# A change to a kernel

A Trainium2 kernel in raw Bass. Each change is traced through the code before it is run; then its result is given, and at the end why.

## The inputs

From the reference program:

~~~python
D_MODEL = 1024
BATCH = 1
SEQ = 512
DEPTH = 2
N_MIXERS = 4
HEAD_DIM = 64
ROPE_THETA = 10000.0
NORM_EPS = 1e-6
PLE_DIM = 256
Q_BLOCK = 128
NEG_INF = -1e30
DIFF_HEADS = D_MODEL // (2 * HEAD_DIM)
DIFF_VDIM = 2 * HEAD_DIM
DIFF_IN = 4 * DIFF_HEADS * HEAD_DIM + DIFF_HEADS * DIFF_VDIM
DIFF_OUT = DIFF_HEADS * DIFF_VDIM
DIFF_LAMBDA_STD = 0.1
NSA_HEADS = D_MODEL // HEAD_DIM
NSA_GROUPS = 4
NSA_CMP_LEN = 32
NSA_CMP_STRIDE = 16
NSA_CMP_HIDDEN = 128
NSA_SLC_BLOCK = 64
NSA_TOPN = 16
NSA_N_LOCAL = 2
NSA_WINDOW = 512
NSA_Q_CHUNK = 16
NSA_FORCE_BONUS = 1e4
NSA_IN = NSA_HEADS * HEAD_DIM + 6 * NSA_GROUPS * HEAD_DIM + 3 * NSA_HEADS
NSA_OUT = NSA_HEADS * HEAD_DIM
MOBA_HEADS = D_MODEL // HEAD_DIM
MOBA_BLOCK = 256
MOBA_TOPK = 3
MOBA_Q_CHUNK = 8
MOBA_IN = 3 * MOBA_HEADS * HEAD_DIM
MOBA_OUT = MOBA_HEADS * HEAD_DIM
DIL_PATTERNS = ((128, 1), (512, 4), (2048, 16))
DIL_HEADS = 8
DIL_Q_BLOCK = 64
DIL_IN = len(DIL_PATTERNS) * 3 * DIL_HEADS * HEAD_DIM
~~~

The reference program's inputs, by name, type and shape:

~~~text
x: float32 [1, 512, 1024]
p: float32 [2, 1, 512, 256]
positions: int32 [1, 512]
norm_gains: float32 [2, 4, 1024]
ple_norm_g: float32 [2, 1024]
ple_gate_w: float32 [2, 1024, 1024]
ple_proj_w: float32 [2, 256, 1024]
ffn_w_up: float32 [2, 1024, 5632]
ffn_conv_w: float32 [2, 3, 5632]
ffn_conv_b: float32 [2, 5632]
ffn_w_down: float32 [2, 2816, 1024]
diff_w_in: float32 [1, 1024, 3072]
diff_w_out: float32 [1, 1024, 1024]
diff_lam_q1: float32 [1, 64]
diff_lam_k1: float32 [1, 64]
diff_lam_q2: float32 [1, 64]
diff_lam_k2: float32 [1, 64]
diff_subln_g: float32 [1, 128]
nsa_w_in: float32 [1, 1024, 2608]
nsa_w_out: float32 [1, 1024, 1024]
nsa_ck_pos: float32 [1, 32, 64]
nsa_ck_w1: float32 [1, 32, 64, 128]
nsa_ck_w2: float32 [1, 128, 64]
nsa_cv_pos: float32 [1, 32, 64]
nsa_cv_w1: float32 [1, 32, 64, 128]
nsa_cv_w2: float32 [1, 128, 64]
moba_w_in: float32 [0, 1024, 3072]
moba_w_out: float32 [0, 1024, 1024]
dil_w_in: float32 [0, 1024, 4608]
dil_w_out: float32 [0, 512, 1024]
~~~

## The kernel

This version passes the check below. Parts that the changes do not touch are left out, as marked.

~~~python
from contextlib import ExitStack, contextmanager
import math
import numpy as np
import concourse.bass as bass
import concourse.mybir as mybir
F32 = mybir.dt.float32
F32R = mybir.dt.float32r
BF16 = mybir.dt.bfloat16
I32 = mybir.dt.int32
ALU = mybir.AluOpType
ACT = mybir.ActivationFunctionType
AX = mybir.AxisListType
P = 128
SEQ = 512
D = 1024
TT = SEQ // P
KT = D // P
HEAD = 64
HALF = D // 2
LAYERS = 2
EPS = 1e-6
# ... lines 22 to 27 stand in the diff
GHEADS = D // HEAD // GROUPS
CMP_LEN = 32
CMP_STRIDE = 16
N_CMP = (SEQ - CMP_LEN) // CMP_STRIDE + 1
N_PAD = 32
CMP_HIDDEN = 128
FF = 2816
# ... lines 35 to 41 stand in the diff
                  ("gate0a", 4), ("ple0", 2), ("gate0b", 4),
                  ("cmp", GROUPS), ("branch", 1), ("group", 4 * GROUPS), ("out1", 8), ("up1", 2 * FT),
                  ("down1", FT), ("gate1a", 4), ("ple1", 2), ("gate1b", 4)):
    PLAN[_name] = _at
    _at += _n
UNITS = _at
# ... lines 48 to 56 left out
class Chain:
    def __init__(self, engine, sem):
        self.engine, self.sem, self.base, self.n = engine, sem, 0, 0
    def step(self, ins):
        ins.then_inc(self.sem, 1)
        self.n += 1
    def link(self, ins):
        self.step(ins)
        self.engine.wait_ge(self.sem, self.base + self.n)
    @contextmanager
    def loop(self, start, end, per):
        before = self.base + self.n
        with self.engine.Fori(start, end) as i:
            self.base, self.n = before + per * (i - start), 0
            yield i
            assert self.n == per, (self.n, per)
        self.base, self.n = before + per * (end - start), 0
def trunk(nc, x_in, w_in, const_in, gain_in, conv_in, subln_in, lam_in, pos_in, pT_in, w1_in,
          cpos_in, w2_in, out):
    ctx = ExitStack()
    with ctx:
        def sb(name, shape, dt=F32, on=ctx):
            return on.enter_context(nc.sbuf_tensor(name, shape, dt))
        x = sb("x", [P, TT, D])
        nT_hi = sb("nT_hi", [P, KT, SEQ], F32R)
        nT_lo = sb("nT_lo", [P, KT, SEQ], F32R)
# ... lines 83 to 103 left out
        junk = sb("junk", [P, D], BF16)
        y0 = sb("y0", [P, TT, HALF])
        mx = sb("mx", [P, TT, 2])
# ... lines 107 to 113 stand in the diff
            with ExitStack() as on:
                return [sb(*part, on=on) for part in parts]
# ... lines 116 to 118 left out
        (V, oT0_hi, oT0_lo, qT0, qT1, kT0, kT1, sh, t1, t2, pr, amix, pT, o_raw, o_nrm, o_sq) = overlay(
            ("V", [P, TT, D], F32), ("oT0_hi", [P, KT, SEQ], F32R), ("oT0_lo", [P, KT, SEQ], F32R),
            ("qT0", [P, SEQ], F32), ("qT1", [P, SEQ], F32), ("kT0", [P, SEQ], F32), ("kT1", [P, SEQ], F32),
            ("sh", [P, SEQ], F32), ("t1", [P, SEQ], F32), ("t2", [P, SEQ], F32),
            ("pr", [P, 2, 2, SEQ], F32), ("amix", [P, 2, SEQ], F32), ("pT", [P, 2, SEQ], F32),
            ("o_raw", [P, TT, P], F32), ("o_nrm", [P, TT, P], F32), ("o_sq", [P, TT, P], F32))
# ... lines 125 to 132 left out
        (oT1_hi, oT1_lo, kcmp, Vblk, gates, w1, zb, hid_k, hid_v, cpos, w2, ksh, kt1, kt2, kr) = overlay(
# ... lines 134 to 136 left out
            ("ksh", [HEAD, SEQ], F32), ("kt1", [HEAD, SEQ], F32), ("kt2", [HEAD, SEQ], F32),
            ("kr", [HEAD, SEQ], F32))
        (_, _, _, _, _, cm, Vg, vT, KK, Qa0, Qa1, Qx0, Qx1, gsh, gt1, gt2, gp, gpT, sc, pc, pcT, oc,
# ... lines 140 to 146 stand in the diff
            ("sc", [P, TT, GHEADS, N_PAD], F32), ("pc", [P, TT, GHEADS, N_PAD], F32),
# ... lines 148 to 168 stand in the diff
        """.split()
        S = {n: ctx.enter_context(nc.semaphore(n)) for n in names}
        block = ctx.enter_context(nc.Block())
        def tok(t):
            return slice(t * P, (t + 1) * P)
        @block.sync
        def _(sp):
# ... lines 176 to 190 left out
                sp.wait_ge(S["x_updated"], 4 * (3 * LAYERS - 1) + t + 1)
                sp.dma_start(out[:, t, :], x[:, t, :]).then_inc(S["out_done"], 16)
# ... lines 193 to 207 stand in the diff
            link = chain.link
            def signal(ins, name, value):
                ins.then_inc(S[name], 1)
                act.wait_ge(S[name], value)
            def w_high(u, i=0, per=0):
                if u >= UNITS:
                    return
                if u >= RING:
                    act.wait_ge(S["units_done"], u + 1 - RING + per * i)
                act.wait_ge(S[f"w_in{u % RAW}"], 16 * (u // RAW + 1) + 16 * (per // RAW) * i)
                act.activation(w_hi[u % RING][:, :], w_raw[u % RAW][:, :], ACT.Copy).then_inc(S["w_hi_done"], 1)
# ... lines 219 to 239 left out
            def output_norm(r, phase, name, n, q):
# ... lines 241 to 243 left out
                for t in range(TT):
                    act.wait_ge(S["y0_done"], 4 * r + t + 1)
                    link(act.activation(junk[:, 0:HALF], y0[:, t, :], ACT.Square, accum_out=yss[:, 0, t:t + 1]))
                    link(act.activation(yst[:, 0, t:t + 1], yss[:, 0, t:t + 1], ACT.Identity, bias=eps[:, :],
                                        scale=1.0 / D))
# ... lines 249 to 269 left out
            def mlp(layer, name):
                U = PLAN[name]
                def pair(i, p, peeled):
# ... lines 273 to 277 left out
                    def affine(v, dst, bank):
                        act.wait_ge(S["units_done"], U + 2 * j + v + 1)
                        f = j + v * FT
                        signal(act.activation(dst, bank[:, :], ACT.Identity, bias=conv[:, bass.ds(4 * f + 3, 1)],
                                              scale=conv[:, bass.ds(4 * f + 2, 1)]),
# ... lines 283 to 369 left out
            def exps(h, qt):
                for c in range(2):
                    act.wait_ge(S["negmax_done"], 4 * h + qt + 1)
                    if not (isinstance(h, int) and h == 0 and qt < 2):
                        act.wait_ge(S["mix_done"], 4 * h + qt - 1)
# ... lines 375 to 382 left out
            def p_turned(h, qt):
                act.wait_ge(S["mixT_done"], 4 * h + qt + 1)
                if not (isinstance(h, int) and h == 0 and qt < 2):
# ... lines 386 to 391 stand in the diff
                                      ACT.Identity, scale=subg[:, :]), "oThi_done", h + 1)
            def head(h, p, first=False, last=False, i=0, per=0, u=0):
                parity[0] = p
# ... lines 395 to 407 stand in the diff
                p_turned(h, 3)
            UH = PLAN["qk"] + RING
            w_high(UH)
# ... lines 411 to 420 stand in the diff
            gains(2, 1)
            mlp(0, "up0")
# ... lines 423 to 432 left out
            act.wait_ge(S["units_done"], PLAN["branch"] + 1)
# ... lines 434 to 442 left out
            for h in range(GHEADS):
                signal(act.activation(Vblk[32 * h:32 * h + 32, :, HEAD * h:HEAD * h + HEAD],
# ... lines 445 to 450 stand in the diff
                def gexps(h, qt):
                    n = (qt + 1) * P
                    for c in range(2):
                        act.wait_ge(S["gnegmax_done"], step(h, qt) + 1)
                        if not (first and h == 0 and qt < 2):
                            act.wait_ge(S["gT_done"], 2 * step(h, qt) - 2)
# ... lines 457 to 460 left out
                def gp_turned(h, qt):
                    n = (qt + 1) * P
                    act.wait_ge(S["gT_done"], 2 * step(h, qt) + 1)
                    if not (first and h == 0 and qt < 2):
# ... lines 465 to 504 stand in the diff
            output_norm(3, 4, "down1", FT, 5)
            embed(1, None, 5)
        @block.vector
        def _(dve):
            chain = Chain(dve, S["chain_dve"])
            link = chain.link
            def signal(ins, name, value):
                ins.then_inc(S[name], 1)
                dve.wait_ge(S[name], value)
# ... lines 514 to 529 left out
            def output_norm(r, phase, name, n, q):
                U = PLAN[name]
                dve.wait_ge(S["units_done"], U + n // 2)
# ... lines 533 to 553 left out
            def rope(bank, dst, name, value, rows=slice(0, P), tmp=None):
                s_, a_, b_ = tmp
                chain.step(dve.tensor_tensor(a_, bank[rows, :], cosT[rows, :], ALU.mult))
                link(dve.stream_shuffle(s_, bank[rows, :], [(n + 16) % 32 for n in range(32)]))
                link(dve.tensor_tensor(b_, s_, sinT[rows, :], ALU.mult))
                signal(dve.tensor_tensor(dst, a_, b_, ALU.add), name, value)
            def mlp(layer, name):
                U = PLAN[name]
                del U
                def pair(i, p):
                    j = 2 * i + p
                    def taps(v, dst, bank):
# ... lines 566 to 569 left out
                        last = dve.scalar_tensor_tensor(dst[:, 2:SEQ], bank[:, 0:SEQ - 2], conv[:, bass.ds(4 * f, 1)],
# ... lines 571 to 656 left out
            for half in range(2):
                dve.wait_ge(S["units_done"], PLAN["v"] + 4 * (half + 1))
                for t in range(TT):
                    signal(dve.tensor_copy(V[:, t, half * HALF:(half + 1) * HALF], (A, B)[half][t][:, :]), "v_done",
# ... lines 661 to 669 stand in the diff
                dve.wait_ge(S["probs_done"], 8 * h + 2 * qt + 2)
                link(dve.tensor_scalar(st1[:, 0:1], sums[:, p, qt, 1:2], 1e-30, None, ALU.max))
                link(dve.reciprocal(st1[:, 1:2], st1[:, 0:1]))
                link(dve.scalar_tensor_tensor(st1[:, 2:3], sums[:, p, qt, 0:1], neg_lam[:, :], st1[:, 1:2],
                                              ALU.mult, ALU.mult))
                if not (isinstance(h, int) and h == 0 and qt < 2):
                    dve.wait_ge(S["mixT_done"], 4 * h + qt - 1)
                signal(dve.scalar_tensor_tensor(amix[:, qt % 2, 0:n], pr[:, qt % 2, 1, 0:n], st1[:, 2:3],
# ... lines 678 to 705 stand in the diff
                signal(dve.scalar_tensor_tensor(
                    oT0_lo[:, bass.ds(h, 1), :].rearrange("p a n -> p (a n)"), A[2][:, :], subg[:, :],
                    oT0_hi[:, bass.ds(h, 1), :].rearrange("p a n -> p (a n)").bitcast(F32), ALU.mult, ALU.subtract),
                    "oTlo_done", h + 1)
            def head_rope(h, p, k):
                dve.wait_ge(S["units_done"], PLAN["qk"] + 2 * h + k + 1)
                rope(A[k], (qT, kT)[k][p][:, :], "rope_done", 2 * h + k + 1, tmp=(sh[:, :], t1[:, :], t2[:, :]))
            def head(h, p, first=False, last=False):
# ... lines 714 to 729 stand in the diff
                if not last:
                    head_rope(h + 1, 1 - p, 1)
# ... lines 732 to 738 stand in the diff
            o_variance(DIFF_HEADS - 1, 1)
            o_normed(DIFF_HEADS - 1)
# ... lines 741 to 749 left out
            for g in range(GROUPS):
                dve.wait_ge(S["units_done"], PLAN["cmp"] + g + 1)
# ... lines 752 to 756 left out
                for rows, src in ((keys, kr), (values, A[g])):
                    for m in range(CMP_LEN // CMP_STRIDE):
                        win = (src[:, :] if rows is keys else src[rows, :]).rearrange("p (n l) -> p n l", l=CMP_STRIDE)
                        ls = slice(m * CMP_STRIDE, (m + 1) * CMP_STRIDE)
                        signal(dve.tensor_tensor(
                            zb[rows, g, :, ls], win[:, m:m + N_CMP, :],
                            cpos[rows, ls].unsqueeze(1).broadcast_to([HEAD, N_CMP, CMP_STRIDE]), ALU.add),
# ... lines 764 to 845 stand in the diff
            embed(1, None, 5)
        @block.tensor
        def _(pe):
            def weights(u, u0=None):
                pe.wait_ge(S["w_lo_done"], u)
            def transpose(dst, src):
                return pe.matmul(dst, src, ident[:, :], start=True, stop=True, is_transpose=True)
# ... lines 853 to 860 left out
            def features(bank, slot, rhs_hi, rhs_lo, part=None, n_k=KT):
                steps = [(k, pas) for k in range(n_k) for pas in range(3)]
                if part is not None:
                    steps = steps[8 * part:8 * part + 8]
                for k, pas in steps:
                    w = (w_hi, w_hi, w_lo)[pas][slot]
                    r = (rhs_hi, rhs_lo, rhs_hi)[pas]
                    m = pe.matmul(bank[:, :], w[:, k * P:(k + 1) * P], r[:, k, :], start=(k, pas) == (0, 0),
                                  stop=(k, pas) == (n_k - 1, 2))
                return m
# ... lines 871 to 911 left out
            def mlp(layer, name, q):
                U = PLAN[name]
                pe.wait_ge(S["nlo_done"], 8 * q + 8)
                def pair(i, p, peeled):
# ... lines 916 to 969 left out
            def scores(h, p, qt):
# ... lines 971 to 977 left out
                for c in range(2):
                    pe.matmul(B[2 * (qt % 2) + c][:, n - P:n], ident_b[:, :], causal_b[:, :], start=False,
                              stop=True).then_inc(S["scores_done"], 1)
            def turn_mix(h, qt):
                pe.wait_ge(S["mix_done"], 4 * h + qt + 1)
                if not (isinstance(h, int) and h == 0 and qt == 0):
                    pe.wait_ge(S["pT_done"], 4 * h + qt)
                for kb in range(qt + 1):
                    m = transpose(A[2][:, kb * P:(kb + 1) * P], amix[:, qt % 2, kb * P:(kb + 1) * P])
                m.then_inc(S["mixT_done"], 1)
            def values(h, qt):
                pe.wait_ge(S["pT_done"], 4 * h + qt + 1)
                if qt == 0 and not (isinstance(h, int) and h == 0):
                    pe.wait_ge(S["oraw_done"], h)
# ... lines 992 to 994 left out
                m.then_inc(S["pv_done"], 1)
            def turn_o(h):
                pe.wait_ge(S["onrm_done"], h + 1)
                for t in range(TT):
                    m = transpose(A[2][:, tok(t)], o_nrm[:, t, :])
                m.then_inc(S["oT_done"], 1)
            def head(h, p, first=False, last=False):
# ... lines 1002 to 1005 left out
                pe.wait_ge(S["rope_done"], 2 * h + 2)
                scores(h, p, 0)
                scores(h, p, 1)
                proj(0)
                turn_mix(h, 0)
# ... lines 1011 to 1023 stand in the diff
                turn_mix(h, 3)
                values(h, 3)
# ... lines 1026 to 1035 left out
            pe.wait_ge(S["oTlo_done"], DIFF_HEADS)
# ... lines 1037 to 1042 left out
            for g in range(GROUPS):
                weights(U + g + 1)
                features(A[g], (U + g) % RING, nT_hi, nT_lo).then_inc(S["units_done"], 1)
# ... lines 1046 to 1055 left out
            m.then_inc(S["units_done"], 1)
            pe.wait_ge(S["cmpw_in"], 48)
            pe.wait_ge(S["zb_done"], 4 * GROUPS)
# ... lines 1059 to 1067 left out
                      stop=True).then_inc(S["kv_done"], 1)
            for g in range(GROUPS):
                m = pe.matmul(B[3][0:N_PAD, P + HEAD * g:P + HEAD * g + HEAD], hid_v[:, g, :], w2[:, 1, :],
# ... lines 1071 to 1106 stand in the diff
                        pass
                    else:
                        pe.wait_ge(S["gprobs_done"], 2 * step(h, qt) - 2)
# ... lines 1110 to 1116 left out
                def gturn(h, qt):
                    pe.wait_ge(S["gprobs_done"], 2 * step(h, qt) + 2)
                    if not (first and h == 0 and qt == 0):
                        pe.wait_ge(S["gpTa_done"], step(h, qt))
                        pe.wait_ge(S["gpTv_done"], step(h, qt))
                    for c in range(2):
                        for kb in range(qt + 1):
                            m = transpose(A[2 + c][:, kb * P:(kb + 1) * P], gp[:, qt % 2, c, kb * P:(kb + 1) * P])
                        m.then_inc(S["gT_done"], 1)
# ... lines 1126 to 1164 stand in the diff
            embed(1, None, 5)
def by_features(w):
    k, n = w.shape
# ... lines 1168 to 1174 left out
def pack(i):
# ... lines 1176 to 1186 left out
    pair = lambda a, b, g: np.concatenate([part[a][:, g * HEAD:(g + 1) * HEAD], part[b][:, g * HEAD:(g + 1) * HEAD]], 1)
# ... lines 1188 to 1203 left out
def constants():
# ... lines 1205 to 1212 left out
    last = np.arange(N_PAD) * CMP_STRIDE + CMP_LEN - 1
# ... lines 1214 to 1246 left out
~~~

## The check

Each version is built for the chip and then run in the instruction-level simulator with its race detector on. The run must end, and the outputs must be finite and agree with the reference within bounds. A version can fail by a data race, a semaphore race, a deadlock, NaN or inf, wrong values, a read of memory that it has not written, or a refusal by the build. The simulator fills memory that was never written with NaN and refuses most reads of bytes that still belong to an earlier tile.

## Change 1, to the kernel above

~~~diff
--- before.py
+++ after.py
@@ -22,6 +22,7 @@
 SCALE = HEAD ** -0.5
 MASKED = -1e30
 THETA = 10000.0
+NEWTON = 3
 DIFF_HEADS = D // (2 * HEAD)
 LAMBDA_INIT = 0.8 - 0.6 * math.exp(-0.3 * 0)
 GROUPS = 4
@@ -35,7 +36,6 @@
 FT = FF // P
 PLE = 256
 RING = 4
-NEWTON = 3
 RAW = 2
 PLAN, _at = {}, 0
 for _name, _n in (("v", 8), ("qk", 2 * DIFF_HEADS), ("out0", 8), ("up0", 2 * FT), ("down0", FT),
@@ -107,7 +107,8 @@
         nm = sb("nm", [P, TT, 2])
         sums = sb("sums", [P, 2, TT, 2])
         st1 = sb("st1", [P, 4])
-        osum = sb("osum", [P, 4, TT])
+        osum = sb("osum", [P, 3, TT])
+        coef = sb("coef", [P, 2, TT])
         st2 = sb("st2", [P, 2, TT, 2])
         cst = sb("cst", [P, 3, TT * GHEADS])
         def overlay(*parts):
@@ -140,7 +141,7 @@
          og, opair) = overlay(
             *[("again_" + n, s, d) for n, s, d in keep1],
             ("cm", [P, 2, TT * N_PAD], F32),
-            ("Vg", [P, TT, P], F32), ("vT", [P, SEQ], F32), ("KK", [P, SEQ], F32),
+            ("Vg", [P, TT, P + HEAD], F32), ("vT", [P, SEQ], F32), ("KK", [P, SEQ], F32),
             ("Qa0", [P, SEQ], F32), ("Qa1", [P, SEQ], F32), ("Qx0", [P, SEQ], F32), ("Qx1", [P, SEQ], F32),
             ("gsh", [P, SEQ], F32), ("gt1", [P, SEQ], F32), ("gt2", [P, SEQ], F32),
             ("gp", [P, 2, 2, SEQ], F32), ("gpT", [P, 2, 2, SEQ], F32),
@@ -148,21 +149,22 @@
             ("pcT", [P, TT, P], F32), ("oc", [P, TT, GHEADS, HEAD], F32),
             ("og", [P, TT, P], F32), ("opair", [P, TT, P], F32))
         Qa, Qx = [Qa0, Qa1], [Qx0, Qx1]
-        PS = [ctx.enter_context(nc.psum_tensor(f"bank{i}", [P, 512], F32)) for i in range(8)]
-        A, B = PS[:4], PS[4:]
+        banks_a = ctx.enter_context(nc.psum_tensor("banks_a", [P, 4, 512], F32))
+        banks_b = ctx.enter_context(nc.psum_tensor("banks_b", [P, 4, 512], F32))
+        A, B = [banks_a[:, n, :] for n in range(4)], [banks_b[:, n, :] for n in range(4)]
         names = """
         x_in consts_in gain_in gpost_in conv_in lamv_in pos_in sub_in
         w_in0 w_in1 w_hi_done w_lo_done units_done tile_done
         consts_ready ang_ready rope_in rope_tab lam_sum lam_exp lam_ready start_done
         std_done xn_done xT_done nhi_done nlo_done x_updated
         y0_done ystd_done v_done
-        rope_done scores_done negmax_done probs_done mix_done mixT_done pT_done pv_done
+        rope_done scores_done negmax_done probs_done mix_done mixT_done ovar_done orinv_done pT_done pv_done
         oraw_done onrm_done oT_done oThi_done oTlo_done
         aff_done gateconv_done conv_done gelu_done h_done hhi_done hlo_done
         ple_in pehi_done pelo_done sig_done xhalf_done
         cmpw_in zb_done hid_done gelc_done kv_done kvc_done gates_done pad_ready cm_in
         groupkv_done gqx_done vT_done vTt_done vg_done
-        csc_done cexp_in cexp_done cp_done cpT_done cpTc_done coc_done oc_done
+        csc_done cread_done cexp_in cexp_done cp_done cpT_done cpTc_done coc_done oc_done
         gscores_done gnegmax_done gprobs_done gT_done gpTa_done gpTv_done gpv_done
         oread_done opair_done goT_done goThi_done goTlo_done
         out_done chain_act chain_dve chain_pool
@@ -193,15 +195,44 @@
             sp.wait_ge(S["out_done"], 16 * TT)
         @block.gpsimd
         def _(pool):
+            chain = Chain(pool, S["chain_pool"])
+            link = chain.link
+            for n, c in enumerate((-0.5, 1.5)):
+                link(pool.memset(coef[:, n, :], c))
             def low(k, slot, u1):
                 pool.wait_ge(S["w_hi_done"], u1)
                 pool.tensor_tensor(w_lo[slot][:, :], w_raw[k % RAW][:, :], w_hi[slot][:, :].bitcast(F32),
                                    ALU.subtract).then_inc(S["w_lo_done"], 1)
-            with pool.Fori(0, UNITS // RING) as i:
-                for k in range(RING):
-                    low(k, k, i * RING + (k + 1))
-            for u in range(UNITS // RING * RING, UNITS):
-                low(u, u % RING, u + 1)
+            def lows(start, end):
+                whole = (end - start) // RING
+                with pool.Fori(0, whole) as i:
+                    for k in range(RING):
+                        low(start + k, (start + k) % RING, start + i * RING + (k + 1))
+                for u in range(start + whole * RING, end):
+                    low(u, u % RING, u + 1)
+            def o_rinv(h):
+                pool.wait_ge(S["ovar_done"], h + 1)
+                v, e, y = osum[:, 0, :], osum[:, 1, :], osum[:, 2, :]
+                link(pool.tensor_tensor(v, v, coef[:, 0, :], ALU.mult))
+                for n in range(NEWTON):
+                    link(pool.tensor_tensor(e, y, y, ALU.mult))
+                    link(pool.tensor_tensor(e, e, v, ALU.mult))
+                    link(pool.tensor_tensor(e, e, coef[:, 1, :], ALU.add))
+                    last = pool.tensor_tensor(y, y, e, ALU.mult)
+                    if n < NEWTON - 1:
+                        link(last)
+                last.then_inc(S["orinv_done"], 1)
+            ahead = PLAN["qk"] + RING + 4
+            lows(0, ahead)
+            with chain.loop(0, (DIFF_HEADS - 2) // 2, 2 * 4 * NEWTON) as i:
+                for p in range(2):
+                    o_rinv(2 * i + p)
+                    for k in range(2):
+                        u = ahead + 2 * p + k
+                        low(u, u % RING, u + 4 * i + 1)
+            o_rinv(DIFF_HEADS - 2)
+            o_rinv(DIFF_HEADS - 1)
+            lows(ahead + 2 * (DIFF_HEADS - 2), UNITS)
         @block.scalar
         def _(act):
             chain = Chain(act, S["chain_act"])
@@ -386,6 +417,13 @@
                     act.wait_ge(S["pv_done"], 4 * h + qt - 1)
                 n = (qt + 1) * P
                 signal(act.activation(pT[:, qt % 2, 0:n], A[2][:, 0:n], ACT.Copy), "pT_done", 4 * h + qt + 1)
+            def o_out(h):
+                act.wait_ge(S["pv_done"], 4 * h + 4)
+                if not (isinstance(h, int) and h == 0):
+                    act.wait_ge(S["onrm_done"], h)
+                link(act.activation(o_sq[:, :, :], A[3].rearrange("p (t n) -> p t n", t=TT), ACT.Square))
+                signal(act.activation(o_raw[:, :, :], A[3].rearrange("p (t n) -> p t n", t=TT), ACT.Copy),
+                       "oraw_done", h + 1)
             def oT_high(h):
                 act.wait_ge(S["oT_done"], h + 1)
                 signal(act.activation(oT0_hi[:, bass.ds(h, 1), :].rearrange("p a n -> p (a n)"), A[2][:, :],
@@ -395,13 +433,15 @@
                 exps(h, 0)
                 exps(h, 1)
                 p_turned(h, 0)
+                if not first:
+                    o_out(h - 1)
                 exps(h, 2)
-                if not first:
-                    oT_high(h - 1)
                 p_turned(h, 1)
                 exps(h, 3)
                 if not last:
                     w_high(u, i, per)
+                if not first:
+                    oT_high(h - 1)
                 p_turned(h, 2)
                 if not last:
                     w_high(u + 1, i, per)
@@ -411,10 +451,11 @@
             w_high(UH + 1)
             act.wait_ge(S["lam_ready"], 1)
             head(0, 0, first=True, u=UH + 2)
-            with chain.loop(0, (DIFF_HEADS - 2) // 2, 0) as i:
+            with chain.loop(0, (DIFF_HEADS - 2) // 2, 2) as i:
                 for p in range(2):
                     head(2 * i + (p + 1), (p + 1) % 2, i=i, per=4, u=UH + 4 + 2 * p)
             head(DIFF_HEADS - 1, 1, last=True)
+            o_out(DIFF_HEADS - 1)
             oT_high(DIFF_HEADS - 1)
             gains(1, None)
             output_norm(0, 0, "out0", 8, 1)
@@ -445,6 +486,10 @@
                                       B[3][0:N_PAD, P:P + GROUPS * HEAD].rearrange("p (g n) -> p g n", g=GROUPS),
                                       ACT.Copy), "kvc_done", h + 1)
             act.dma_start(cm[:, 0, :], const_in[:, C_CMP:C_ALL]).then_inc(S["cm_in"], 16)
+            def goT_high(pair):
+                act.wait_ge(S["goT_done"], pair + 1)
+                signal(act.activation(oT1_hi[:, bass.ds(pair, 1), :].rearrange("p a n -> p (a n)"),
+                                      A[2][:, :], ACT.Copy), "goThi_done", pair + 1)
             def group(g, first, i=0, u=0, per=0):
                 def step(h, qt):
                     return 16 * g + 4 * h + qt
@@ -465,40 +510,40 @@
                         act.wait_ge(S["gpv_done"], step(h, qt) - 1)
                     signal(act.activation(gpT[:, qt % 2, 0, 0:n], A[2][:, 0:n], ACT.Copy), "gpTa_done",
                            step(h, qt) + 1)
-                def goT_high(pair):
-                    act.wait_ge(S["goT_done"], 2 * g + pair + 1)
-                    signal(act.activation(oT1_hi[:, bass.ds(2 * g + pair, 1), :].rearrange("p a n -> p (a n)"),
-                                          A[2][:, :], ACT.Copy), "goThi_done", 2 * g + pair + 1)
                 for k in range(4):
                     w_high(u + k, i, per)
-                for n in range(2):
-                    act.wait_ge(S["groupkv_done"], 3 * g + 2 + n)
-                    link(act.activation(Qx[n][0:HEAD, :], Qa[n][HEAD:P, :], ACT.Copy))
-                    signal(act.activation(Qx[n][HEAD:P, :], Qa[n][0:HEAD, :], ACT.Copy), "gqx_done", 2 * g + n + 1)
-                act.wait_ge(S["units_done"], PLAN["group"] + 4 * g + 4)
-                signal(act.activation(vT[:, :], A[1][:, :], ACT.Copy), "vT_done", g + 1)
-                act.wait_ge(S["vTt_done"], g + 1)
-                signal(act.activation(Vg[:, :, :], B[0][:, :].rearrange("p (t n) -> p t n", t=TT), ACT.Copy),
-                       "vg_done", g + 1)
-                act.wait_ge(S["cexp_in"], g + 1)
-                signal(act.activation(pc[:, :, :, :], sc[:, :, :, :], ACT.Exp, scale=SCALE), "cexp_done", g + 1)
-                act.wait_ge(S["cpT_done"], g + 1)
-                signal(act.activation(pcT[:, :, :], A[3][:, :].rearrange("p (t n) -> p t n", t=TT), ACT.Copy),
-                       "cpTc_done", g + 1)
+                    if k == 1 and not first:
+                        goT_high(2 * g - 1)
+                    if k in (1, 2):
+                        n = k - 1
+                        act.wait_ge(S["groupkv_done"], 3 * g + 2 + n)
+                        link(act.activation(Qx[n][0:HEAD, :], Qa[n][HEAD:P, :], ACT.Copy))
+                        signal(act.activation(Qx[n][HEAD:P, :], Qa[n][0:HEAD, :], ACT.Copy), "gqx_done", 2 * g + n + 1)
+                signal(act.activation(vT[:, :], B[3][:, :], ACT.Copy), "vT_done", g + 1)
                 seq = [(h, qt) for h in range(GHEADS) for qt in range(TT)]
                 gexps(*seq[0])
                 gexps(*seq[1])
+                act.wait_ge(S["vTt_done"], g + 1)
+                v3 = A[0].rearrange("p (t n) -> p t n", t=TT)
+                link(act.activation(Vg[:, :, 0:P], v3, ACT.Copy))
+                signal(act.activation(Vg[:, :, P:P + HEAD], v3[:, :, 0:HEAD], ACT.Copy), "vg_done", g + 1)
+                act.wait_ge(S["cexp_in"], g + 1)
+                signal(act.activation(pc[:, :, :, :], sc[:, :, :, :], ACT.Exp, scale=SCALE), "cexp_done", g + 1)
                 for n, (h, qt) in enumerate(seq):
                     gp_turned(h, qt)
                     if n + 2 < len(seq):
                         gexps(*seq[n + 2])
+                    if n == 1:
+                        act.wait_ge(S["cpT_done"], g + 1)
+                        signal(act.activation(pcT[:, :, :], A[3].rearrange("p (t n) -> p t n", t=TT), ACT.Copy),
+                               "cpTc_done", g + 1)
                     if (h, qt) == (2, 2):
-                        goT_high(0)
-                goT_high(1)
+                        goT_high(2 * g)
             UG = PLAN["group"] + RING
             group(0, True, u=UG)
-            with chain.loop(1, GROUPS, 2) as g:
+            with chain.loop(1, GROUPS, 3) as g:
                 group(g, False, i=g, u=UG, per=4)
+            goT_high(2 * GROUPS - 1)
             output_norm(2, 3, "out1", 8, 4)
             gains(5, 3)
             mlp(1, "up1")
@@ -661,9 +706,9 @@
                            4 * half + t + 1)
             def maxima(h, qt, scores, negmax, step):
                 n = (qt + 1) * P
-                for c in range(2):
-                    dve.wait_ge(S[scores], 2 * step + c + 1)
-                    link(dve.tensor_reduce(mx[:, qt, c:c + 1], B[2 * (qt % 2) + c][:, 0:n], AX.X, ALU.max))
+                dve.wait_ge(S[scores], 2 * step + 2)
+                b = 2 * (qt % 2)
+                link(dve.tensor_reduce(mx[:, qt, :], banks_b[:, b:b + 2, 0:n], AX.X, ALU.max))
                 signal(dve.tensor_scalar(nm[:, qt, :], mx[:, qt, :], -SCALE, None, ALU.mult), negmax, step + 1)
             def mix(h, p, qt):
                 n = (qt + 1) * P
@@ -678,28 +723,19 @@
                                                 pr[:, qt % 2, 0, 0:n], ALU.mult, ALU.add),
                        "mix_done", 4 * h + qt + 1)
             def o_variance(h, p):
-                dve.wait_ge(S["pv_done"], 4 * h + 4)
-                signal(dve.tensor_copy(o_raw[:, :, :], A[3][:, :].rearrange("p (t n) -> p t n", t=TT)),
-                       "oraw_done", h + 1)
-                link(dve.tensor_tensor(o_sq[:, :, :], o_raw[:, :, :], o_raw[:, :, :], ALU.mult))
-                link(dve.tensor_reduce(osum[:, 0, :], o_sq[:, :, :], AX.X, ALU.add))
-                link(dve.tensor_scalar(st2[:, 0, :, 0], sums[:, p, :, 0], 1e-30, None, ALU.max))
-                link(dve.reciprocal(osum[:, 3, :], st2[:, 0, :, 0]))
-                link(dve.tensor_tensor(osum[:, 0, :], osum[:, 0, :], osum[:, 3, :], ALU.mult))
-                link(dve.tensor_tensor(osum[:, 0, :], osum[:, 0, :], osum[:, 3, :], ALU.mult))
-                link(dve.tensor_scalar(osum[:, 0, :], osum[:, 0, :], 1.0 / P, EPS, ALU.mult, ALU.add))
+                dve.wait_ge(S["oraw_done"], h + 1)
+                chain.step(dve.tensor_reduce(osum[:, 0, :], o_sq[:, :, :], AX.X, ALU.add))
+                link(dve.tensor_scalar(osum[:, 1, :], sums[:, p, :, 0], 1e-30, None, ALU.max))
+                link(dve.scalar_tensor_tensor(osum[:, 1, :], osum[:, 1, :], EPS, osum[:, 1, :], ALU.mult, ALU.mult))
+                link(dve.scalar_tensor_tensor(osum[:, 0, :], osum[:, 0, :], 1.0 / P, osum[:, 1, :], ALU.mult,
+                                              ALU.add))
+                y = osum[:, 2, :].bitcast(I32)
+                link(dve.tensor_scalar(y, osum[:, 0, :].bitcast(I32), 1, None, ALU.arith_shift_right))
+                signal(dve.tensor_scalar(y, y, -1.0, float(0x5F3759DF), ALU.mult, ALU.add), "ovar_done", h + 1)
             def o_normed(h):
-                v, y, e = osum[:, 0, :], osum[:, 2, :], osum[:, 1, :]
-                link(dve.tensor_scalar(y.bitcast(I32), v.bitcast(I32), 1, None, ALU.arith_shift_right))
-                link(dve.tensor_scalar(y.bitcast(I32), y.bitcast(I32), -1.0, float(0x5F3759DF), ALU.mult, ALU.add))
-                for _ in range(NEWTON):
-                    link(dve.tensor_tensor(e, y, y, ALU.mult))
-                    link(dve.tensor_tensor(e, e, v, ALU.mult))
-                    link(dve.tensor_scalar(e, e, -0.5, 1.5, ALU.mult, ALU.add))
-                    link(dve.tensor_tensor(y, y, e, ALU.mult))
-                link(dve.tensor_tensor(osum[:, 3, :], osum[:, 3, :], osum[:, 2, :], ALU.mult))
+                dve.wait_ge(S["orinv_done"], h + 1)
                 signal(dve.tensor_tensor(o_nrm[:, :, :], o_raw[:, :, :],
-                                         osum[:, 3, :].unsqueeze(2).broadcast_to([P, TT, P]), ALU.mult),
+                                         osum[:, 2, :].unsqueeze(2).broadcast_to([P, TT, P]), ALU.mult),
                        "onrm_done", h + 1)
             def oT_low(h):
                 dve.wait_ge(S["oThi_done"], h + 1)
@@ -714,16 +750,16 @@
                 maxima(h, 0, "scores_done", "negmax_done", 4 * h)
                 maxima(h, 1, "scores_done", "negmax_done", 4 * h + 1)
                 mix(h, p, 0)
+                maxima(h, 2, "scores_done", "negmax_done", 4 * h + 2)
                 if not first:
                     o_variance(h - 1, 1 - p)
-                maxima(h, 2, "scores_done", "negmax_done", 4 * h + 2)
+                mix(h, p, 1)
+                maxima(h, 3, "scores_done", "negmax_done", 4 * h + 3)
                 if not first:
                     o_normed(h - 1)
-                mix(h, p, 1)
+                mix(h, p, 2)
                 if not first:
                     oT_low(h - 1)
-                maxima(h, 3, "scores_done", "negmax_done", 4 * h + 3)
-                mix(h, p, 2)
                 if not last:
                     head_rope(h + 1, 1 - p, 0)
                 mix(h, p, 3)
@@ -732,7 +768,7 @@
             head_rope(0, 0, 0)
             head_rope(0, 0, 1)
             head(0, 0, first=True)
-            with chain.loop(0, (DIFF_HEADS - 2) // 2, 2 * (8 + 12 + 6 + 7 + 3 + 4 * NEWTON)) as i:
+            with chain.loop(0, (DIFF_HEADS - 2) // 2, 2 * (4 + 12 + 6 + 5)) as i:
                 for p in range(2):
                     head(2 * i + (p + 1), (p + 1) % 2)
             head(DIFF_HEADS - 1, 1, last=True)
@@ -764,82 +800,97 @@
                             "zb_done", 4 * g + 2 * (rows is values) + m + 1)
             dve.wait_ge(S["cm_in"], 16)
             link(dve.tensor_scalar(cm[:, 1, :], cm[:, 0, :], -MASKED, MASKED, ALU.mult, ALU.add))
+            def goT_low(pair):
+                dve.wait_ge(S["goThi_done"], pair + 1)
+                signal(dve.tensor_tensor(
+                    oT1_lo[:, bass.ds(pair, 1), :].rearrange("p a n -> p (a n)"), A[2][:, :],
+                    oT1_hi[:, bass.ds(pair, 1), :].rearrange("p a n -> p (a n)").bitcast(F32), ALU.subtract),
+                    "goTlo_done", pair + 1)
             def group(g, first):
                 def step(h, qt):
                     return 16 * g + 4 * h + qt
                 U = PLAN["group"]
                 tmp = (gsh[:, :], gt1[:, :], gt2[:, :])
-                for n, dst in enumerate((KK, Qa[0], Qa[1])):
-                    dve.wait_ge(S["units_done"], U + 4 * g + (n + 1))
-                    rope((A[0], A[2], A[3])[n], dst[:, :], "groupkv_done", 3 * g + n + 1, tmp=tmp)
-                dve.wait_ge(S["csc_done"], g + 1)
                 flat = "p t h n -> p (t h) n"
+                seq = [(h, qt) for h in range(GHEADS) for qt in range(TT)]
                 def over_heads(mask):
                     return mask.rearrange("p (t n) -> p t n", t=TT)
-                s4 = B[2][:, :].rearrange("p (t h n) -> p t h n", t=TT, h=GHEADS)
-                for h in range(GHEADS):
-                    link(dve.tensor_tensor(sc[:, :, h, :], s4[:, :, h, :], over_heads(cm[:, 1, :]), ALU.add))
-                link(dve.tensor_reduce(cst[:, 0, :], sc[:, :, :, :].rearrange(flat), AX.X, ALU.max))
-                signal(dve.tensor_tensor(sc[:, :, :, :].rearrange(flat), sc[:, :, :, :].rearrange(flat),
-                                         cst[:, 0, :].unsqueeze(2).broadcast_to([P, TT * GHEADS, N_PAD]), ALU.subtract),
-                       "cexp_in", g + 1)
-                dve.wait_ge(S["cexp_done"], g + 1)
-                for h in range(GHEADS):
-                    link(dve.tensor_tensor(pc[:, :, h, :], pc[:, :, h, :], over_heads(cm[:, 0, :]), ALU.mult))
-                signal(dve.tensor_reduce(cst[:, 1, :], pc[:, :, :, :].rearrange(flat), AX.X, ALU.add), "cp_done", g + 1)
-                link(dve.tensor_scalar(cst[:, 1, :], cst[:, 1, :], 1e-30, None, ALU.max))
-                link(dve.reciprocal(cst[:, 2, :], cst[:, 1, :]))
-                for t in range(TT):
-                    link(dve.tensor_tensor(cst[:, 2, t * GHEADS:(t + 1) * GHEADS], cst[:, 2, t * GHEADS:(t + 1) * GHEADS],
-                                           gates[:, t, bass.ds(12 * g, 12)].rearrange("p (h b) -> p h b", b=3)[:, :, 0],
-                                           ALU.mult))
-                dve.wait_ge(S["coc_done"], g + 1)
-                for m, bank in enumerate((A[0], A[3])):
-                    src = bank[:, :].rearrange("p (th n) -> p th n", n=HEAD)
-                    dst = oc[:, 2 * m:2 * m + 2, :, :].rearrange("p t h n -> p (t h) n")
-                    signal(dve.tensor_tensor(dst, src, cst[:, 2, 8 * m:8 * m + 8].unsqueeze(2).broadcast_to([P, 8, HEAD]),
-                                             ALU.mult), "oc_done", 2 * g + m + 1)
                 def gp_turned(h, qt):
                     n = (qt + 1) * P
                     dve.wait_ge(S["gT_done"], 2 * step(h, qt) + 2)
                     signal(dve.tensor_copy(gpT[:, qt % 2, 1, 0:n], A[3][:, 0:n]), "gpTv_done", step(h, qt) + 1)
                 def post(h):
-                    dve.wait_ge(S["gpv_done"], step(h, TT - 1) + 1)
                     link(dve.tensor_scalar(st2[:, 0, :, :], sums[:, h % 2, :, :], 1e-30, None, ALU.max))
                     link(dve.reciprocal(st2[:, 1, :, :], st2[:, 0, :, :]))
                     link(dve.tensor_tensor(st2[:, 0, :, :], st2[:, 1, :, :], gates[:, :, bass.ds(12 * g + (3 * h + 1), 2)],
                                            ALU.mult))
-                    signal(dve.tensor_tensor(og[:, :, :].rearrange("p t (b n) -> p (t b) n", b=2),
-                                             A[h % 2][:, :].rearrange("p (tb n) -> p tb n", n=HEAD),
-                                             st2[:, 0, :, :].rearrange("p t b -> p (t b)").unsqueeze(2)
-                                             .broadcast_to([P, 2 * TT, HEAD]), ALU.mult), "oread_done", 4 * g + h + 1)
+                    dve.wait_ge(S["gpv_done"], step(h, TT - 1) + 1)
+                    og4 = og[:, :, :].rearrange("p t (b n) -> p b t n", b=2)
+                    for c in range(2):
+                        ins = dve.tensor_tensor(og4[:, c, :, :], A[c].rearrange("p (t n) -> p t n", t=TT)[:, :, 0:HEAD],
+                                                st2[:, 0, :, c].unsqueeze(2).broadcast_to([P, TT, HEAD]), ALU.mult)
+                        signal(ins, "oread_done", 8 * g + 2 * h + c + 1)
                     link(dve.tensor_tensor(og[:, :, 0:HEAD], og[:, :, 0:HEAD], og[:, :, HEAD:P], ALU.add))
                     if h == 2:
                         dve.wait_ge(S["goT_done"], 2 * g + 1)
                     signal(dve.tensor_tensor(opair[:, :, HEAD * (h % 2):HEAD * (h % 2) + HEAD], og[:, :, 0:HEAD],
                                              oc[:, :, h, :], ALU.add), "opair_done", 4 * g + h + 1)
-                def goT_low(pair):
-                    dve.wait_ge(S["goThi_done"], 2 * g + pair + 1)
-                    signal(dve.tensor_tensor(
-                        oT1_lo[:, bass.ds(2 * g + pair, 1), :].rearrange("p a n -> p (a n)"), A[2][:, :],
-                        oT1_hi[:, bass.ds(2 * g + pair, 1), :].rearrange("p a n -> p (a n)").bitcast(F32), ALU.subtract),
-                        "goTlo_done", 2 * g + pair + 1)
-                seq = [(h, qt) for h in range(GHEADS) for qt in range(TT)]
+                for n, dst in enumerate((KK, Qa[0], Qa[1])):
+                    dve.wait_ge(S["units_done"], U + 4 * g + (n + 1))
+                    rope(B[n], dst[:, :], "groupkv_done", 3 * g + n + 1, tmp=tmp)
+                    if n == 1 and not first:
+                        goT_low(2 * g - 1)
+                dve.wait_ge(S["csc_done"], g + 1)
+                s4 = A[1].rearrange("p (t h n) -> p t h n", t=TT, h=GHEADS)
+                for h in range(GHEADS):
+                    signal(dve.tensor_tensor(sc[:, :, h, :], s4[:, :, h, :], over_heads(cm[:, 1, :]), ALU.add),
+                           "cread_done", 4 * g + h + 1)
                 maxima(None, seq[0][1], "gscores_done", "gnegmax_done", step(*seq[0]))
                 maxima(None, seq[1][1], "gscores_done", "gnegmax_done", step(*seq[1]))
+                link(dve.tensor_reduce(cst[:, 0, :], sc[:, :, :, :].rearrange(flat), AX.X, ALU.max))
+                signal(dve.tensor_tensor(sc[:, :, :, :].rearrange(flat), sc[:, :, :, :].rearrange(flat),
+                                         cst[:, 0, :].unsqueeze(2).broadcast_to([P, TT * GHEADS, N_PAD]), ALU.subtract),
+                       "cexp_in", g + 1)
+                def blocks():
+                    dve.wait_ge(S["cexp_done"], g + 1)
+                    for h in range(GHEADS):
+                        chain.step(dve.tensor_tensor(pc[:, :, h, :], pc[:, :, h, :], over_heads(cm[:, 0, :]), ALU.mult))
+                    dve.wait_ge(chain.sem, chain.base + chain.n)
+                    signal(dve.tensor_reduce(cst[:, 1, :], pc[:, :, :, :].rearrange(flat), AX.X, ALU.add), "cp_done",
+                           g + 1)
+                def blocks_out():
+                    link(dve.tensor_scalar(cst[:, 1, :], cst[:, 1, :], 1e-30, None, ALU.max))
+                    link(dve.reciprocal(cst[:, 2, :], cst[:, 1, :]))
+                    for t in range(TT):
+                        ts_ = slice(t * GHEADS, (t + 1) * GHEADS)
+                        chain.step(dve.tensor_tensor(
+                            cst[:, 2, ts_], cst[:, 2, ts_],
+                            gates[:, t, bass.ds(12 * g, 12)].rearrange("p (h b) -> p h b", b=3)[:, :, 0], ALU.mult))
+                    dve.wait_ge(chain.sem, chain.base + chain.n)
+                    dve.wait_ge(S["coc_done"], g + 1)
+                    for m, bank in enumerate((A[2], A[3])):
+                        src = bank.rearrange("p (th n) -> p th n", n=HEAD)
+                        dst = oc[:, 2 * m:2 * m + 2, :, :].rearrange("p t h n -> p (t h) n")
+                        signal(dve.tensor_tensor(
+                            dst, src, cst[:, 2, 8 * m:8 * m + 8].unsqueeze(2).broadcast_to([P, 8, HEAD]), ALU.mult),
+                            "oc_done", 2 * g + m + 1)
                 for n, (h, qt) in enumerate(seq):
                     gp_turned(h, qt)
                     if n + 2 < len(seq):
                         maxima(None, seq[n + 2][1], "gscores_done", "gnegmax_done", step(*seq[n + 2]))
-                    if h and qt == 1:
+                    if n == 0:
+                        blocks()
+                    if n == 2:
+                        blocks_out()
+                    if h and qt == 0:
                         post(h - 1)
                     if (h, qt) == (2, 2):
-                        goT_low(0)
+                        goT_low(2 * g)
                 post(GHEADS - 1)
-                goT_low(1)
             group(0, True)
-            with chain.loop(1, GROUPS, 3 * 3 + 5 + 4 + 2 + TT + 16 * 2 + 4 * 4) as g:
+            with chain.loop(1, GROUPS, 3 * 3 + 1 + 4 + 2 + TT + 16 + 4 * 4) as g:
                 group(g, False)
+            goT_low(2 * GROUPS - 1)
             output_norm(2, 3, "out1", 8, 4)
             mlp(1, "up1")
             output_norm(3, 4, "down1", FT, 5)
@@ -1011,13 +1062,13 @@
                 scores(h, p, 2)
                 proj(1)
                 values(h, 0)
-                if not first:
-                    turn_o(h - 1)
-                    pe.wait_ge(S["oTlo_done"], h)
                 turn_mix(h, 1)
                 scores(h, p, 3)
                 proj(2, 3)
                 values(h, 1)
+                if not first:
+                    turn_o(h - 1)
+                    pe.wait_ge(S["oTlo_done"], h)
                 turn_mix(h, 2)
                 proj(4, 5)
                 values(h, 2)
@@ -1071,36 +1122,51 @@
                               start=True, stop=True)
             m.then_inc(S["kv_done"], 1)
             pe.wait_ge(S["kvc_done"], GHEADS)
+            def gturn_o(pair):
+                pe.wait_ge(S["opair_done"], 2 * pair + 2)
+                for t in range(TT):
+                    m = transpose(A[2][:, tok(t)], opair[:, t, :])
+                m.then_inc(S["goT_done"], 1)
+                pe.wait_ge(S["goTlo_done"], pair + 1)
             def group(g, first):
                 def step(h, qt):
                     return 16 * g + 4 * h + qt
                 U = PLAN["group"]
+                for n in range(4):
+                    weights(4 * g + (U + n + 1))
+                    if n < 2 and not first:
+                        pe.wait_ge(S["gprobs_done"], 32 * g)
+                    features(B[n], (U + n) % RING, nT_hi, nT_lo).then_inc(S["units_done"], 1)
+                    if n == 1 and not first:
+                        gturn_o(2 * g - 1)
+                pe.wait_ge(S["gqx_done"], 2 * g + 2)
                 if not first:
-                    pe.wait_ge(S["goTlo_done"], 2 * g)
-                for n, bank in enumerate((A[0], A[2], A[3], A[1])):
-                    weights(4 * g + (U + n + 1))
-                    features(bank, (U + n) % RING, nT_hi, nT_lo).then_inc(S["units_done"], 1)
-                pe.wait_ge(S["vT_done"], g + 1)
-                for t in range(TT):
-                    m = transpose(B[0][:, tok(t)], vT[:, tok(t)])
-                m.then_inc(S["vTt_done"], 1)
-                pe.wait_ge(S["gqx_done"], 2 * g + 2)
+                    pe.wait_ge(S["oread_done"], 8 * g)
                 for t in range(TT):
                     for h in range(GHEADS):
                         q = (Qa, Qx)[h % 2][h // 2]
-                        m = pe.matmul(B[2][:, (t * GHEADS + h) * N_PAD:(t * GHEADS + h + 1) * N_PAD],
+                        m = pe.matmul(A[1][:, (t * GHEADS + h) * N_PAD:(t * GHEADS + h + 1) * N_PAD],
                                       q[0:HEAD, tok(t)], kcmp[:, bass.ds(g, 1), :].rearrange("p a n -> p (a n)"),
                                       start=True, stop=True)
                 m.then_inc(S["csc_done"], 1)
-                pe.wait_ge(S["cp_done"], g + 1)
-                for t in range(TT):
-                    m = transpose(A[3][:, tok(t)], pc[:, t, :, :].rearrange("p h n -> p (h n)"))
-                m.then_inc(S["cpT_done"], 1)
-                pe.wait_ge(S["cpTc_done"], g + 1)
-                for t in range(TT):
-                    m = pe.matmul((A[0], A[3])[t // 2][:, 256 * (t % 2):256 * (t % 2) + 256], pcT[:, t, :],
-                                  Vblk[:, bass.ds(g, 1), :].rearrange("p a n -> p (a n)"), start=True, stop=True)
-                m.then_inc(S["coc_done"], 1)
+                def vturn():
+                    for t in range(TT):
+                        m = transpose(A[0][:, tok(t)], vT[:, tok(t)])
+                    m.then_inc(S["vTt_done"], 1)
+                def cturn():
+                    pe.wait_ge(S["cp_done"], g + 1)
+                    pe.wait_ge(S["gpTv_done"], step(0, 1) + 1)
+                    for t in range(TT):
+                        m = transpose(A[3][:, tok(t)], pc[:, t, :, :].rearrange("p h n -> p (h n)"))
+                    m.then_inc(S["cpT_done"], 1)
+                def cvalues():
+                    pe.wait_ge(S["cpTc_done"], g + 1)
+                    pe.wait_ge(S["gpTa_done"], step(0, 2) + 1)
+                    pe.wait_ge(S["gpTv_done"], step(0, 2) + 1)
+                    for t in range(TT):
+                        m = pe.matmul(A[2 + t // 2][:, 256 * (t % 2):256 * (t % 2) + 256], pcT[:, t, :],
+                                      Vblk[:, bass.ds(g, 1), :].rearrange("p a n -> p (a n)"), start=True, stop=True)
+                    m.then_inc(S["coc_done"], 1)
                 def gscores(h, qt):
                     n = (qt + 1) * P
                     if h == 0 and qt < 2:
@@ -1126,39 +1192,41 @@
                 def gvalues(h, qt):
                     pe.wait_ge(S["gpTa_done"], step(h, qt) + 1)
                     pe.wait_ge(S["gpTv_done"], step(h, qt) + 1)
-                    if qt == 0 and h >= 2:
-                        pe.wait_ge(S["oread_done"], 4 * g + h - 1)
+                    if (h, qt) == (0, 0):
+                        pe.wait_ge(S["vg_done"], g + 1)
+                        pe.wait_ge(S["cread_done"], 4 * g + 4)
+                    elif qt == 0:
+                        pe.wait_ge(S["oread_done"], 8 * g + 2 * h)
                     for c in range(2):
                         for kb in range(qt + 1):
-                            m = pe.matmul(A[h % 2][:, qt * P + HEAD * c:qt * P + HEAD * c + HEAD],
-                                          gpT[:, qt % 2, c, kb * P:(kb + 1) * P], Vg[:, kb, HEAD * c:HEAD * c + HEAD],
-                                          start=kb == 0, stop=kb == qt)
+                            m = pe.matmul(A[c][:, tok(qt)], gpT[:, qt % 2, c, kb * P:(kb + 1) * P],
+                                          Vg[:, kb, HEAD * c:HEAD * c + P], start=kb == 0, stop=kb == qt)
                     m.then_inc(S["gpv_done"], 1)
-                def gturn_o(pair):
-                    pe.wait_ge(S["opair_done"], 4 * g + 2 * pair + 2)
-                    pe.wait_ge(S["gpTa_done"], step(2, 2) + 1 if pair == 0 else step(3, 3) + 1)
-                    for t in range(TT):
-                        m = transpose(A[2][:, tok(t)], opair[:, t, :])
-                    m.then_inc(S["goT_done"], 1)
-                    pe.wait_ge(S["goTlo_done"], 2 * g + pair + 1)
                 seq = [(h, qt) for h in range(GHEADS) for qt in range(TT)]
-                pe.wait_ge(S["vg_done"], g + 1)
-                pe.wait_ge(S["oc_done"], 2 * g + 2)
                 gscores(*seq[0])
+                pe.wait_ge(S["vT_done"], g + 1)
                 gscores(*seq[1])
+                vturn()
                 for n, (h, qt) in enumerate(seq):
                     gturn(h, qt)
                     if n + 2 < len(seq):
                         gscores(*seq[n + 2])
                     if n:
                         gvalues(*seq[n - 1])
+                    if n == 1:
+                        cturn()
+                        pe.wait_ge(S["cpTc_done"], g + 1)
+                    if n == 2:
+                        cvalues()
+                        pe.wait_ge(S["oc_done"], 2 * g + 2)
                     if (h, qt) == (2, 2):
-                        gturn_o(0)
+                        pe.wait_ge(S["gpTa_done"], step(2, 2) + 1)
+                        gturn_o(2 * g)
                 gvalues(*seq[-1])
-                gturn_o(1)
             group(0, True)
             with pe.Fori(1, GROUPS) as g:
                 group(g, False)
+            gturn_o(2 * GROUPS - 1)
             output(PLAN["out1"], 8, 4, oT1_hi, oT1_lo, KT, 2)
             mlp(1, "up1", 4)
             down(1, "down1", 5, 3)
~~~

### Trace

1. The hunks, in order.
 - `NEWTON` moves up. `osum` becomes [P,3,TT] and `coef` [P,2,TT] is new. `Vg` widens to P+HEAD, which is +1024 B.
 - The eight PSUM tensors become `banks_a` and `banks_b`. New semaphores are `ovar_done`, `orinv_done` and `cread_done`.
 - Pool gets a chain, `coef` memsets, `lows` and `o_rinv`.
 - ACT gets `o_out`. `oT_high` moves later, its loop count becomes 2, `goT_high` takes a global pair, and the group order and count (3) change.
 - DVE gets one reduce per `maxima`, a shorter `o_variance` and `o_normed`, a new head order, and a new group with `blocks`, `blocks_out` and two-part `post`.
 - PE moves `turn_o`, puts group features in B[0..3], csc in A[1], vturn in A[0], cturn in A[3], cvalues in A[2] and A[3], and gvalues in A[c].

2. PSUM and space. Two tensors of 4×2 KiB fill exactly 16 KiB per partition. `banks_a[:, n, :]` is one bank, so no matmul crosses a bank. SBUF grows by about 1 KiB; overlay sizes are partly left out, so no sum is formed.

3. Pool counts. `o_rinv` has 1 link, then 4+4+3 for n=0..2, so 12 = 4*NEWTON. Two per trip give 24, the constant given. The final multiply increments `orinv_done` only. Each Pool instruction after another waits on the chain, and both memsets are linked, so no Q7 core lags.

4. Pool unit order. PLAN["qk"]=8 and `ahead`=16, so `lows(0,16)` is four trips. The loop has 3 trips: trip 0 is o_rinv(0), low 16, 17, o_rinv(1), low 18, 19; trip 2 ends at low 27. Then come o_rinv(6), o_rinv(7) and `lows(28, UNITS)`. UNITS is 213, so there are 46 trips (28..211) and one remainder, 212. Slots (28+k)%4=k agree with the ring.

5. Can Pool wait on `ovar_done` while PE waits for a low part? PE in head h computes units 10+2h and 11+2h. Head 1 needs 12 and 13, already done before o_rinv(0). Before o_rinv(h-1), Pool makes low 12+2h and 13+2h, whose `w_high` stands in head h-1. ACT in head h makes 14+2h, whose raw slot last held 12+2h, and that low part precedes o_rinv(h-1). No cycle; it also holds at h=7, where ACT makes none.

6. Differential head order.
 - ACT: exps 0, 1, p_turned 0, o_out(h-1), exps 2, p_turned 1, exps 3, w_high, oT_high.
 - PE: values(h,0) waits `oraw_done` h, given by o_out after p_turned 0, which needs only turn_mix 0. turn_o follows values(h,1), after proj(2,3), which w_high needs.
 - DVE: o_normed(h-1) precedes mix 2 and maxima 3 needs scores 3, which PE issues before turn_o. oT_low after mix 2 needs exps 2 only.
 This order closes without a cycle.

7. Hazards there. turn_o overwrites A[2] after `pT_done` 4h+2, waited in values(h,1). turn_mix 2 comes after `oTlo_done` h. `o_out(h)` waits `onrm_done` h, so `o_sq` and `o_raw` of head h-1 are consumed. `osum` is rewritten by o_variance(h) only after o_normed(h-1) waited `orinv_done`. `sums` of parity 1-p is next written by exps(h+1), behind maxima(h+1), later on DVE than the read.

8. Arithmetic. osum 1 = EPS·s², osum 0 = Σo²/P + EPS·s², y = rsqrt of it. Then o·y equals (o/s)·rsqrt(Σo²/(P s²)+EPS), the old result. Pool scales v by -0.5 after DVE has made the seed from v; e = y²·(-v/2)+1.5. Correct.

9. DVE head count: maxima 4, mix 12, ropes 6, o_variance 1 step plus 4 links = 5; 27 per head matches 4+12+6+5. The first step and next link write different rows, and the link waits for both. ACT count: one link in o_out per head, 2 per trip.

10. `maxima` reads banks b and b+1 after 2*step+2, so both scores are complete. The next writer of that pair waits for probabilities, which follow negmax.

11. Group start, g=1. PE features into B[0] wait `gprobs_done` 32, all 16 steps of group 0. After unit 1, gturn_o(1) waits `opair_done` 4, writes A[2], and waits `goTlo_done` 2. A[2] was free because gvalues of the last step waited `gpTa_done`. ACT calls goT_high(1) after w_high(u+1), and DVE calls goT_low(1) after rope n=1; both need only units 0 and 1. gqx n=0 needs rope 1; gqx n=1 needs rope 2 and follows w_high(u+2). No cycle.

12. The removed wait for unit 4 before the `vT` copy: w_high(u+3) waits PLAN["group"]+4g+4, the same value. That guard holds, since u+3 < UNITS.

13. csc into A[1] waits `oread_done` 8g, all of last group's reads, which also frees A[0] for vturn. gscores(0) writes B[0] and B[1] after `gqx_done` 2g+2, implying three ropes. gscores(1) writes B[2] and B[3] after `vT_done`. Is the group-0 gates bank possibly in B? Its lines are left out; ACT reads the branch unit before the `kvc_done` copies that PE waits for.

14. First steps. gvalues(0,0) waits `vg_done` and `cread_done` 4g+4, freeing A[0] and A[1]. cturn on A[3] waits `gpTv_done` of step 1. `cp_done` comes from blocks at DVE n=0, needing cexp, which ACT does before its loop. ACT copies pcT at n=1 after gexps(3), whose scores PE issued before cturn. cvalues waits both gpT copies of step 2, and PE waits `oc_done` before gturn(3). All close.

15. `Vg` is [v0|v1|v0]. c=0 reads 0:128 and c=1 reads 64:192; the first 64 output columns are v0 and v1. `post` takes exactly 0:HEAD of A[c], gate c. A[c] is single now: gvalues(h,0) waits 8g+2h. post(h-1) runs at DVE n=4h, needs gvalues(h-1,3) at PE n=4h, and precedes PE's need at n=4h+1. No deadlock.

16. Turning pairs: gturn_o(2g) at (2,2) waits `opair_done` 4g+2, from post(1) at n=8, and the gpTa of step (2,2). DVE post(2) at n=12 waits `goT_done` 2g+1. `opair` for the next group is rewritten after goT_low(2g-1). `sums` parity is next written by gexps at n=4h+2, after post at n=4h.

17. DVE group count: ropes 9, reduce 1, blocks 4, blocks_out 2+4, maxima 16, posts 16; equal to the formula. ACT: 2 gqx links plus 1 Vg link is 3. After the loop all three engines handle pair 7.

18. No fault was found. The riskiest new access is gvalues(h,0) into the now unalternated A[0] and A[1]; `pe.wait_ge(S["oread_done"], 8 * g + 2 * h)` closes it. Remaining risk lies in omitted lines, such as bank users before group 0. The forecast is a pass.

Verdict before the run: it passes the check (chance of passing: 87 in 100).

### Result

The version passed the check.

## Why change 1 passed

A near version failed with a data race:

~~~text
PsumBankConflict: PSUM bank conflict (core 0): PE WRITE(banks_b) and the earlier Activation READ(banks_b) both use PSUM bank 7, partitions 0-31, and nothing orders them: the earlier instruction is Activation instruction #469 and engine PE is only synchronized with Activation instructions through #467.
Prior Instruction I-1402 : ACT Activation out=[dt.float32@vT_set:[[512, 128], [1, 512]]] in=[dt.float32@banks_b_set+1536:[[2048, 128], [1, 512]], 0, 1, 0] func=ActivationFunctionType.Copy  update:S[vT_done]++1
[cut]
~~~

From that version to this one:

~~~diff
--- before.py
+++ after.py
@@ -108,5 +108,6 @@
         sums = sb("sums", [P, 2, TT, 2])
         st1 = sb("st1", [P, 4])
-        osum = sb("osum", [P, 4, TT])
+        osum = sb("osum", [P, 3, TT])
+        coef = sb("coef", [P, 2, TT])
         st2 = sb("st2", [P, 2, TT, 2])
         cst = sb("cst", [P, 3, TT * GHEADS])
@@ -197,4 +198,6 @@
             chain = Chain(pool, S["chain_pool"])
             link = chain.link
+            for n, c in enumerate((-0.5, 1.5)):
+                link(pool.memset(coef[:, n, :], c))
             def low(k, slot, u1):
                 pool.wait_ge(S["w_hi_done"], u1)
@@ -211,8 +214,9 @@
                 pool.wait_ge(S["ovar_done"], h + 1)
                 v, e, y = osum[:, 0, :], osum[:, 1, :], osum[:, 2, :]
+                link(pool.tensor_tensor(v, v, coef[:, 0, :], ALU.mult))
                 for n in range(NEWTON):
                     link(pool.tensor_tensor(e, y, y, ALU.mult))
                     link(pool.tensor_tensor(e, e, v, ALU.mult))
-                    link(pool.tensor_scalar(e, e, -0.5, 1.5, ALU.mult, ALU.add))
+                    link(pool.tensor_tensor(e, e, coef[:, 1, :], ALU.add))
                     last = pool.tensor_tensor(y, y, e, ALU.mult)
                     if n < NEWTON - 1:
@@ -221,5 +225,5 @@
             ahead = PLAN["qk"] + RING + 4
             lows(0, ahead)
-            with chain.loop(0, (DIFF_HEADS - 2) // 2, 2 * (4 * NEWTON - 1)) as i:
+            with chain.loop(0, (DIFF_HEADS - 2) // 2, 2 * 4 * NEWTON) as i:
                 for p in range(2):
                     o_rinv(2 * i + p)
@@ -1147,5 +1151,4 @@
                 m.then_inc(S["csc_done"], 1)
                 def vturn():
-                    pe.wait_ge(S["vT_done"], g + 1)
                     for t in range(TT):
                         m = transpose(A[0][:, tok(t)], vT[:, tok(t)])
@@ -1202,4 +1205,5 @@
                 seq = [(h, qt) for h in range(GHEADS) for qt in range(TT)]
                 gscores(*seq[0])
+                pe.wait_ge(S["vT_done"], g + 1)
                 gscores(*seq[1])
                 vturn()
~~~

The version holds at the place where the near one broke. Feature unit 3 of each group fills `B[3]`, and ACT reads it in `act.activation(vT[:, :], B[3][:, :], ACT.Copy)`, which raises `vT_done`. `gscores(*seq[1])` then writes `B[2]` and `B[3]`. `pe.wait_ge(S["vT_done"], g + 1)` stands just before it, so the copy has ended first.

In the near version that wait stood only inside `vturn`, behind `gscores(*seq[1])`. It protected the transposes' read of `vT` but not the bank. The message names the ACT read at `banks_b_set+1536`, which is three banks of 512 in, or `B[3]`. It is instruction #469, and PE was synchronized only through #467. The PE write is not named; it is likely the second score block.

The rule comes from the message, and the Trainium skill's PSUM page agrees: two engines on one bank and quadrant must be ordered. The `coef` edits in the same diff do not bear on this message.

On a chip. No chip run of this version is shown, and a pass in the simulator leaves that open.

The trace in hindsight. The forecast was right. Step 13 decided it: "gscores(1) writes B[2] and B[3] after `vT_done`". Step 18 ranked the reuse of `A[0]` and `A[1]` higher.

Step 3, "Each Pool instruction after another waits on the chain", is false: `low` raises only `w_lo_done` and the last multiply only `orinv_done`. The next `o_rinv` is held by `ovar_done`, behind DVE's wait on `orinv_done`.

Step 6, "oT_low after mix 2 needs exps 2 only", is false: it waits `oThi_done`, raised after exps 3 and `w_high`. No cycle follows, since neither needs `turn_o`.

Steps 10 and 13 rested partly on left-out lines: the differential scores' waits and the gates bank. The pass settles both in the simulator, and the unformed space sum of step 2.

To carry over. When a feature output moves into a bank that score blocks also use, check that PE waits for the ACT copy out of that bank before its first score write there, not merely before PE reads the copied tile.
